# A change to a kernel

A Trainium2 kernel in Tile for eight cores. Each change is traced through the code before it is run; then its result is given, and at the end why.

## The inputs

From the reference program:

~~~python
D_MODEL = 2048
BATCH = 1
SEQ = 512
DEPTH = 1
HEAD_DIM = 64
N_HEADS_A = 16
N_HEADS_B = 16
N_KV_B = 2
REP_B = N_HEADS_B // N_KV_B
D_A = N_HEADS_A * HEAD_DIM
D_B = N_HEADS_B * HEAD_DIM
D_KV_B = N_KV_B * HEAD_DIM
D_MIX = D_A + D_B
IN_COLS = 3 * D_A + D_B + 2 * D_KV_B
N_ALIBI = N_HEADS_A + N_HEADS_B
DILATED_CFG = ((128, 1), (512, 4), (2048, 16))
SWA_WINDOW = 128
BLK = 128
D_FF = -(-(8 * D_MODEL) // (3 * 256)) * 256
EPS = 1e-6
kernel_name = "hybrid_dilated_swa_sink_alibi"
_drawn_inputs = setup_float32
def setup_float32(seed: int = 0) -> dict:
    key = jax.random.key(0)
    ks = jax.random.split(key, 12)
    f32 = jnp.float32
    x = jax.random.normal(ks[0], (BATCH, SEQ, D_MODEL), f32)
    attn_norm = 1.0 + 0.05 * jax.random.normal(ks[1], (DEPTH, D_MODEL), f32)
    w_in = jax.random.normal(ks[2], (DEPTH, D_MODEL, IN_COLS), f32) * D_MODEL ** -0.5
    sinks = 0.5 * jax.random.normal(ks[3], (DEPTH, N_HEADS_B), f32)
    out_norm_a = 1.0 + 0.05 * jax.random.normal(ks[4], (DEPTH, D_A), f32)
    out_norm_b = 1.0 + 0.05 * jax.random.normal(ks[5], (DEPTH, D_B), f32)
    w_out = jax.random.normal(ks[6], (DEPTH, D_MIX, D_MODEL), f32) * D_MIX ** -0.5
    ffn_norm = 1.0 + 0.05 * jax.random.normal(ks[7], (DEPTH, D_MODEL), f32)
    w_gate = jax.random.normal(ks[8], (DEPTH, D_MODEL, D_FF), f32) * D_MODEL ** -0.5
    w_up = jax.random.normal(ks[9], (DEPTH, D_MODEL, D_FF), f32) * D_MODEL ** -0.5
    w_down = jax.random.normal(ks[10], (DEPTH, D_FF, D_MODEL), f32) * D_FF ** -0.5
    final_norm = 1.0 + 0.05 * jax.random.normal(ks[11], (D_MODEL,), f32)
    return {"x": x, "attn_norm": attn_norm, "w_in": w_in, "sinks": sinks,
            "out_norm_a": out_norm_a, "out_norm_b": out_norm_b, "w_out": w_out,
            "ffn_norm": ffn_norm, "w_gate": w_gate, "w_up": w_up, "w_down": w_down,
            "final_norm": final_norm}
def setup_float32(seed=0):
    import zlib
    import numpy as np
    out = dict(_drawn_inputs(seed))
    spreads = {}
    factors = {}
    for name, (base, spread) in spreads.items():
        noise = np.random.default_rng([zlib.crc32(name.encode()), seed]).standard_normal(out[name].shape)
        drawn = base * np.exp(spread * noise) if base else spread * noise
        out[name] = __import__('jax').numpy.asarray(drawn.astype(out[name].dtype))
    for name, factor in factors.items():
        out[name] = (out[name] * factor).astype(out[name].dtype)
    return out
def setup_inputs():
    return {k: jnp.asarray(v).astype(jnp.bfloat16) for k, v in setup_float32(0).items()}
~~~

## The kernel

This version passes the check below. Parts that the changes do not touch are left out, as marked.

~~~python
import contextlib
import numpy as np
from concourse import mybir
import concourse.bass as bass
from concourse.masks import make_identity
ALL = ("core_a", "core_b", "hbm")
BF = mybir.dt.bfloat16
F32 = mybir.dt.float32
ACT = mybir.ActivationFunctionType
ALU = mybir.AluOpType
AX = mybir.AxisListType
ET = mybir.EngineType
# ... lines 13 to 15 left out
def input_shard_spec():
    return {
        "sinks": (None, ALL),
        "out_norm_a": (None, ALL),
        "out_norm_b": (None, ALL),
        "w_out": (None, None, ALL),
        "ffn_norm": (None, ALL),
        "w_gate": (None, None, ALL),
        "w_up": (None, None, ALL),
# ... lines 25 to 27 left out
def tables():
# ... lines 29 to 31 left out
    mult = ((dist <= 128).astype(np.float64) + (dist % 4 == 0) + (dist % 16 == 0)) * (dist >= 0)
    lnm = np.where(mult > 0, np.log(np.maximum(mult, 1e-9)), NEG).astype(np.float32)
# ... lines 34 to 36 left out
    sl = np.stack([[-sa[2 * c], -sa[2 * c + 1], -sb[2 * c], -sb[2 * c + 1]] for c in range(8)])
    return lnm, np.broadcast_to(sl[:, None, :], (8, 128, 4)).astype(np.float32).copy()
# ... lines 39 to 50 left out
def kernel(tc, ins, outs):
    nc = tc.nc
    G = [list(range(8))]
    x = ins["x"][0]
    w_in = ins["w_in"][0]
# ... lines 56 to 59 left out
    def after(later, earlier):
        tc.add_manual_dep(later.ins, earlier.ins.name,
                          mybir.DependencyInfo(mybir.DependencyClass.Sync, mybir.DependencyReason.DATA), reason="order")
    with contextlib.ExitStack() as st:
        st.enter_context(tc.manual_schedule(engines={ET.PE, ET.DVE, ET.Activation, ET.Pool, ET.SP}))
        pool = st.enter_context(tc.sbuf_pool(name="sb", bufs=1))
        rot = st.enter_context(tc.sbuf_pool(name="rot", bufs=3))
# ... lines 67 to 72 stand in the diff
        def bank(tag, shape, dt=F32):
            return psum.tile(shape, dt, tag=tag, name=tag, bufs=nbufs[tag])
        GX = pool.tile([128, 4, 8, 260], BF, name="GX")
        G2 = pool.tile([128, 4, 8, 258], BF, name="G2")
        AC = pool.tile([128, 2, 5, 8, 256], BF, name="AC")
        AR = pool.tile([128, 2, 4, 256], BF, name="AR")
        wd = pool.tile([128, 6, 8, 256], BF, name="wd")
        wdf = wd[:].rearrange("p j r f -> p (j r f)")
        xs = wdf[:, 0:8192].rearrange("p (t d) -> p t d", t=4)
        wkv = wdf[:, 8192:12288].rearrange("p (k c) -> p k c", k=16)
        xT = AC[:].rearrange("p h j r f -> p (h j r f)")[:, 0:8192].rearrange("p (k s) -> p k s", k=16)
        g2f = G2[:].rearrange("p t r f -> p (t r f)")
        X2 = GX[:].rearrange("p i r f -> p (i r f)")[:, 0:8256].rearrange("p (t r f) -> p t r f", t=4, r=8)
        cc = st.enter_context(
            tc.collective(replica_groups=G, shared_outs=[t[:] for t in (GX, G2, AC, AR)], sems=24)
        )
        sems = list(cc.sems)
        def bcast(dst, src, pattern, sizes=None):
            sem = sems.pop(0)
            inc = cc.remote_dma_broadcast_einops(dst.bitcast(F32), src.bitcast(F32), remote_sem=sem, repeat=pattern,
                                                 sizes=sizes)
            trig = cc.last_trigger
            cc.wait_inc(sem, inc, acquire=[dst])
            return trig
        xv = x.rearrange("(t p) d -> p t d", p=128)
        wA = [g2f[:, 2048 * i:2048 * i + 2048].rearrange("p (k c) -> p k c", k=16) for i in range(3)]
# ... lines 99 to 105 stand in the diff
        snk = pool.tile([128, 2], BF, name="snk")
        def ld_x(t):
            nc.sync.dma_start(out=xs[:, t, :], in_=xv[:, t, :])
        def ld_wa(kc):
            for i in range(3):
# ... lines 111 to 126 stand in the diff
        nc.sync.dma_start(out=snk[:], in_=ins["sinks"][:, :].to_broadcast([128, 2]))
        ld_wa(3)
        for kc in range(2):
            nc.sync.dma_start(out=wkv[:, 8 * kc:8 * kc + 8, :], in_=wv[:, 8 * kc:8 * kc + 8, 4096:4352])
# ... lines 131 to 143 stand in the diff
        def load_up_block(b, p, gate, names=("w_gate", "w_up")):
            lo, hi = 256 * b, min(704, 256 * b + 256)
            for n in names:
                w = p.tile([128, 16, hi - lo], BF, name=f"{n}{b}", bufs=1)
                wgu[n, b] = w
                for q in range(2):
                    d = nc.sync.dma_start(out=w[:, 8 * q:8 * q + 8, :],
                                          in_=ins[n][0].rearrange("(k p) c -> p k c", p=128)[:, 8 * q:8 * q + 8, lo:hi])
                    if gate is not None:
                        after(d, gate)
        warm = pool.tile([128, 512], BF, name="warm")
        nc.vector.memset(warm[:], 0.5)
        idb = pool.tile([128, 128], BF, name="idb")
        make_identity(nc, idb[:])
        idf = pool.tile([128, 128], F32, name="idf")
        make_identity(nc, idf[:])
        onf = pool.tile([128, 128], F32, name="onf")
        nc.vector.memset(onf[:], 1.0)
        onb = pool.tile([128, 1], BF, name="onb")
# ... lines 163 to 169 stand in the diff
            w = int(np.prod(dst.shape[1:]))
            nc.gpsimd.tensor_scalar(out=dst, in0=src, scalar1=1.0 / n, scalar2=EPS, op0=ALU.mult, op1=ALU.add)
            nc.gpsimd.tensor_tensor(out=dst, in0=dst, in1=mhalf[:, 0:w], op=ALU.pow)
        def bc_rows(dst, rstd, n):
            ps = bank("S", [128, 128 * n])
            for t in range(n):
                dg = rot.tile([128, 128], F32, name="dg")
                nc.vector.tensor_scalar(out=dg[:], in0=idf[:], scalar1=rstd[:, t:t + 1], scalar2=None, op0=ALU.mult)
                nc.tensor.matmul(ps[:, t * 128:(t + 1) * 128], onf[:], dg[:], start=True, stop=True)
            nc.scalar.copy(out=dst, in_=ps[:])
        nc.gpsimd.iota(dist, pattern=[[-1, 512]], base=384, channel_multiplier=1,
                       allow_small_or_imprecise_dtypes=True)
        mA = [attn.tile([128, 512], F32, name=f"mA{h}") for h in range(2)]
        mB = [attn.tile([128, 256], F32, name=f"mB{h}") for h in range(2)]
        nsk = pool.tile([128, 2], F32, name="nsk")
        LB0 = [attn.tile([128, 129], F32, name=f"LBz{h}") for h in range(2)]
        LB = [[attn.tile([128, 257], F32, name=f"LB{h}{i}") for i in range(2)] for h in range(2)]
        def biases():
            nc.vector.tensor_scalar(out=nsk[:], in0=snk[:], scalar1=-1.0, scalar2=None, op0=ALU.mult)
            for h in range(2):
                nc.vector.tensor_copy(out=LB0[h][:, 128:129], in_=nsk[:, h:h + 1])
                for i in range(2):
                    nc.vector.tensor_copy(out=LB[h][i][:, 256:257], in_=nsk[:, h:h + 1])
                nc.vector.scalar_tensor_tensor(out=mA[h][:], in0=dist, scalar=slc[:, h:h + 1], in1=lnm,
                                               op0=ALU.mult, op1=ALU.add)
                nc.gpsimd.tensor_scalar(out=mB[h][:], in0=dist[:, 256:512], scalar1=slc[:, 2 + h:3 + h], scalar2=None,
                                        op0=ALU.mult)
                nc.gpsimd.affine_select(out=mB[h][:], in_=mB[h][:], compare_op=ALU.is_ge, fill=NEG, base=128,
                                        pattern=[[-1, 256]], channel_multiplier=1)
                nc.gpsimd.affine_select(out=mB[h][:], in_=mB[h][:], compare_op=ALU.is_ge, fill=NEG, base=-1,
                                        pattern=[[1, 256]], channel_multiplier=-1)
        ssq = pool.tile([128, 4, 4], F32, name="ssq")
        rstd1 = pool.tile([128, 4], F32, name="rstd1")
        r1bc = attn.tile([128, 512], F32, name="r1bc")
        qT, kT, vA = [attn.tile([128, 512], BF, name=n) for n in ("qTa", "kTa", "vA")]
        qTb, kTb = [attn.tile([128, 512], BF, name=n) for n in ("qTb", "kTb")]
        vB = attn.tile([128, 256], BF, name="vB")
        acc = {}
        def x_tr(t, kh):
            def f():
                tp = bank("PT", [128, 8, 128], BF)
                for k in range(8):
                    nc.tensor.transpose(tp[:, k, :], xs[:, t, (8 * kh + k) * 128:(8 * kh + k + 1) * 128], idb[:])
                nc.vector.tensor_tensor(out=xT[:, 8 * kh:8 * kh + 8, t * 128:(t + 1) * 128], in0=tp[:],
                                        in1=gcb[:, 8 * kh:8 * kh + 8].unsqueeze(2).to_broadcast([128, 8, 128]),
                                        op=ALU.mult)
# ... lines 216 to 222 stand in the diff
            ts = slice(2 * hf, 2 * hf + 2)
            if n == 1:
                rstd_from(rstd1[:, ts], ssq[:, ts, 0], D)
            else:
                nc.vector.reduce_sum(out=rstd1[:, ts], in_=ssq[:, ts, 0:n], axis=AX.X)
                rstd_from(rstd1[:, ts], rstd1[:, ts], D)
        def qkv_a(kc, hf):
# ... lines 230 to 236 stand in the diff
                    nc.tensor.matmul(qk[:, 0, :], wA[0][:, k, :], r, start=k == 0, stop=k == 15, skip_group_check=True)
                    nc.tensor.matmul(qk[:, 1, :], wA[1][:, k, :], r, start=False, stop=k == 15, skip_group_check=True)
                    for t in range(2):
                        nc.tensor.matmul(v[:, t, :], xT[:, k, 256 * hf + t * 128:256 * hf + (t + 1) * 128],
                                         wA[2][:, k, :], start=(k == 0 and t == 0), stop=k == 15,
                                         skip_group_check=True)
                if kc == 3:
                    hs = slice(256 * hf, 256 * hf + 256)
                    nc.vector.scalar_tensor_tensor(out=qT[:, hs], in0=qk[:, 0, :], scalar=0.125, in1=r1bc[:, hs],
                                                   op0=ALU.mult, op1=ALU.mult)
                    nc.vector.tensor_tensor(out=kT[:, hs], in0=qk[:, 1, :], in1=r1bc[:, hs], op=ALU.mult)
                    for t in range(2):
                        nc.scalar.mul(vA[:, 256 * hf + t * 128:256 * hf + (t + 1) * 128], v[:, t, :],
                                      rstd1[:, 2 * hf + t:2 * hf + t + 1])
            return f
        wg = acf[:, 12288:14336].rearrange("p (k i c) -> p k i c", k=16, i=2)
        vTb = acf[:, 14336:14848]
        def kv_prep(kc):
# ... lines 255 to 292 stand in the diff
                    k0 = 0 if is_a else max(0, t - 1)
                    nb = t + 1 - k0
                    nk = nb * 128
                    nm = rot.tile([128, 2], F32, name="nm", bufs=4)
                    ss = rot.tile([128, 2], F32, name="ss", bufs=4)
                    sps, Ls, Ps = [], [], []
                    for h in range(2):
                        hp = slice(64 * h, 64 * h + 64)
                        sp = bank("S", [128, 512])
                        nc.tensor.matmul(sp[:, 0:nk], q[hp, t * 128:(t + 1) * 128], k[hp, k0 * 128:k0 * 128 + nk],
                                         start=True, stop=True)
# ... lines 304 to 310 stand in the diff
                            bias, init, ne = mB[h][:, 256 - nk:256], nsk[:, h:h + 1], nk + 1
                        nc.vector.tensor_tensor_reduce(out=L[:, 0:nk], in0=sps[h][:, 0:nk], in1=bias, scale=-1.0,
                                                       scalar=init, op0=ALU.add, op1=ALU.min,
                                                       accum_out=nm[:, h:h + 1])
                        P = attn.tile([128, 513], BF, name="P", bufs=4)
                        nc.scalar.activation(out=P[:, 0:ne], in_=L[:, 0:ne], func=ACT.Exp, bias=nm[:, h:h + 1],
                                             scale=-1.0, accum_out=ss[:, h:h + 1])
                        Ps.append(P)
                    st8[t] = (k0, nb, nk, Ps, ss)
                return f
            def s1b(t):
                def f():
                    k0, nb, nk, Ps, ss = st8[t]
                    nc.vector.reciprocal(out=ss[:], in_=ss[:])
                    Pns = []
                    for h in range(2):
                        Pn = attn.tile([128, 512], BF, name="Pn", bufs=4)
                        nc.vector.tensor_scalar(out=Pn[:, 0:nk], in0=Ps[h][:, 0:nk], scalar1=ss[:, h:h + 1],
                                                scalar2=None, op0=ALU.mult)
                        Pns.append(Pn)
                    st8[t] = (k0, nb, nk, Pns)
                return f
            def s2(t):
                def f():
                    k0, nb, nk, Ps = st8[t]
                    pt = bank("PT", [128, 2, nk], BF)
                    for h in range(2):
                        for b in range(nb):
                            nc.tensor.transpose(pt[:, h, b * 128:(b + 1) * 128], Ps[h][:, b * 128:(b + 1) * 128], idb[:])
                    pts = attn.tile([128, 2, 512], BF, name="pts", bufs=2)
                    nc.vector.tensor_copy(out=pts[:, 0, 0:nk], in_=pt[:, 0, :])
                    nc.scalar.copy(out=pts[:, 1, 0:nk], in_=pt[:, 1, :])
                    st8[t] = (k0, nb, pts)
                return f
            def s3(t):
                def f():
                    k0, nb, pts = st8[t]
                    if t % 2 == 0:
                        st8["sq"] = attn.tile([128, 256], BF, name="sq", bufs=2)
                        st8["sd"] = attn.tile([128, 2, 130], BF, name="sd", bufs=4)
                    sq, sd = st8["sq"], st8["sd"]
                    po = bank("po", [128, 128])
                    for h in range(2):
                        hp = slice(64 * h, 64 * h + 64)
                        for b in range(nb):
                            kb = k0 + b
                            vv = (v[:, kb * 128 + 64 * h:kb * 128 + 64 * h + 64] if is_a
                                  else v[:, kb * 64:kb * 64 + 64])
                            nc.tensor.matmul(po[hp, :], vv, pts[:, h, b * 128:(b + 1) * 128], start=b == 0,
                                             stop=b == nb - 1)
                    i = t % 2
                    nc.scalar.activation(out=sq[:, 128 * i:128 * i + 128], in_=po[:], func=ACT.Square)
                    nc.vector.tensor_scalar(out=sd[:, i, 0:128], in0=po[:], scalar1=gc[:, gcol:gcol + 1], scalar2=None,
                                            op0=ALU.mult)
                return f
            def s4():
                sq, sd = st8["sq"], st8["sd"]
                pq = bank("po", [128, 2])
                for i in range(2):
                    nc.tensor.matmul(pq[:, i:i + 1], sq[:, 128 * i:128 * i + 128], onb[:], start=True, stop=True)
                nc.scalar.copy(out=sd[:, :, 128:130].bitcast(F32).rearrange("p t o -> p (t o)"), in_=pq[:])
                gw = GX[:, go + hf, :, :]
                trig[is_a, hf] = bcast(gw, sd[:].rearrange("p t f -> p (t f)"), "R p f -> S p R f")
            return {"s1": s1, "s1b": s1b, "s2": s2, "s3": s3, "s4": s4}
        x1 = pool.tile([128, 4, 256], F32, name="x1")
        rab = pool.tile([128, 2, 4], F32, name="rab")
        def w_out(hf):
            st8 = {}
            def part(t, i):
                def f():
                    if t % 2 == 0:
                        st8[i] = bank("mm", [128, 2, 256])
                    for r in range(8):
                        o = 130 * (t % 2)
                        nc.tensor.matmul(st8[i][:, t % 2, :], GX[:, 2 * i + hf, r, o:o + 128], wo[:, 8 * i + r, :], start=r == 0,
                                         stop=r == 7)
                return f
            def stats(i):
                def f():
                    for t in (2 * hf, 2 * hf + 1):
                        o = 130 * (t % 2) + 128
                        nc.vector.reduce_sum(out=rab[:, i, t:t + 1],
                                             in_=GX[:, 2 * i + hf, :, o:o + 2].bitcast(F32).rearrange("p r o -> p (r o)"), axis=AX.X)
                    ts = slice(2 * hf, 2 * hf + 2)
                    rstd_from(rab[:, i, ts], rab[:, i, ts], 1024)
                return f
            def fin_a(t):
                def f():
                    nc.vector.scalar_tensor_tensor(out=x1[:, t, :], in0=st8[0][:, t % 2, :], scalar=rab[:, 0, t:t + 1],
                                                   in1=xo[:, t, :], op0=ALU.mult, op1=ALU.add)
                return f
            def finx(t):
                def f():
                    x1b = rot.tile([128, 256], BF, name="x1b", bufs=2)
                    nc.vector.scalar_tensor_tensor(out=x1b[:], in0=st8[1][:, t % 2, :], scalar=rab[:, 1, t:t + 1],
                                                   in1=x1[:, t, :], op0=ALU.mult, op1=ALU.add)
                    st8["x", t] = x1b
                return f
            def fint(t):
# ... lines 410 to 440 stand in the diff
            for t in (2 * hf, 2 * hf + 1):
                nc.vector.reduce_sum(out=rstd2[:, t:t + 1],
                                     in_=G2[:, t, :, 256:258].bitcast(F32).rearrange("p r o -> p (r o)"), axis=AX.X)
# ... lines 444 to 450 stand in the diff
            def mm(i, k0):
# ... lines 452 to 458 stand in the diff
                                         start=k == 0, stop=k == 15)
                return f
# ... lines 461 to 475 stand in the diff
                    g, u = gs[0:64, 0, :], gs[0:64, 1, :]
                nc.scalar.activation(out=sl[0:n], in_=g, func=ACT.Silu)
                nc.vector.tensor_tensor(out=ac[0:n], in0=sl[0:n], in1=u, op=ALU.mult)
                if j < 5:
                    bcast(AC[:, hf, j, :, :], ac[:], "R p f -> S p R f")
                else:
                    bcast(AR[:, hf, :, :], ac[0:64], "R (a b) f -> S (R a) b f", {"a": 16, "b": 4})
            ps = [mm(0, 0), mm(0, 8)] + ([mm(1, 0), mm(1, 8)] if j < 5 else [])
            last = ps.pop()
            return ps + [lambda: (last(), fin())]
        s3 = pool.tile([128, 4, 258], BF, name="s3")
        rf = pool.tile([128, 4], F32, name="rf")
        def down(t, lp, wd):
            pd = bank("mm", [128, 256])
            ts = slice((t % 2) * 128, (t % 2) * 128 + 128)
            for j in range(5):
                for r in range(8):
                    nc.tensor.matmul(pd[:], AC[:, t // 2, j, r, ts], wd[:, j, r, :], start=(j == 0 and r == 0), stop=False)
            for b in range(4):
# ... lines 495 to 501 stand in the diff
        def finish(t, lp):
            nc.vector.reduce_sum(out=rf[:, t:t + 1],
                                 in_=X2[:, t, :, 256:258].bitcast(F32).rearrange("p r o -> p (r o)"),
                                 axis=AX.X)
            rstd_from(rf[:, t:t + 1], rf[:, t:t + 1], D)
            ot = lp.tile([128, 8, 256], BF, name="ot")
            nc.vector.tensor_scalar(out=ot[:], in0=X2[:, t, :, 0:256], scalar1=rf[:, t:t + 1],
                                    scalar2=None, op0=ALU.mult)
            nc.sync.dma_start(out=out[t * 128:(t + 1) * 128, :], in_=ot[:].rearrange("p r c -> p (r c)"))
        def dummy(n):
            def f():
                ps = bank("po", [128, 512])
                for _ in range(n):
                    nc.tensor.matmul(ps[:], warm[:, 0:128], warm[:], start=True, stop=True)
# ... lines 516 to 651 stand in the diff
            if t > 0:
                finish(t - 1, lp)
        finish(3, lp)
~~~

## The check

Each version is built for the chip and then run in the instruction-level simulator with its race detector on. The run must end, and the outputs must be finite and agree with the reference within bounds. A version can fail by a data race, a semaphore race, a deadlock, NaN or inf, wrong values, a read of memory that it has not written, or a refusal by the build. The simulator fills memory that was never written with NaN and refuses most reads of bytes that still belong to an earlier tile. Tile gives a tile its slot at its first write; tiles of one tag take their slots in the order in which the code first writes them, while other ready work may be reordered; a deadlock over slots is found when the kernel is built.

## Change 1, to the kernel above

~~~diff
--- before.py
+++ after.py
@@ -67,6 +67,7 @@
         attn_cm = tc.sbuf_pool(name="attn", bufs=1, side="right")
         attn = attn_cm.__enter__()
         psum = st.enter_context(tc.psum_pool(name="ps", bufs=1))
+        upl = st.enter_context(tc.sbuf_pool(name="upl", bufs=2))
         early_cm = tc.sbuf_pool(name="early", bufs=1)
         early = early_cm.__enter__()
         nbufs = {"mm": 3, "S": 2, "PT": 2, "po": 1}
@@ -99,7 +100,8 @@
         acf = AC[:].rearrange("p h j r f -> p (h j r f)")
         wA.append(acf[:, 10240:12288].rearrange("p (k c) -> p k c", k=16))
         wv = w_in.rearrange("(k p) c -> p k c", p=128)
-        gains = early.tile([20, 128], BF, name="gains")
+        gains = early.tile([16, 128], BF, name="gains")
+        gain2 = early.tile([4, 128], BF, name="gain2")
         aux = AR[:].rearrange("p h b f -> p (h b f)").bitcast(F32)
         lnm, dist = aux[:, 0:512], aux[:, 512:1024]
         slc = pool.tile([128, 4], F32, name="slc")
@@ -111,16 +113,14 @@
                 nc.sync.dma_start(out=wA[i][:, 4 * kc:4 * kc + 4, :],
                                   in_=wv[:, 4 * kc:4 * kc + 4, bass.ds(pid * 128 + 1024 * i, 128)])
         nc.scalar.dma_start(out=gains[0:16, :], in_=ins["attn_norm"][0].rearrange("(k p) -> k p", p=128))
-        nc.scalar.dma_start(out=gains[16:17, :], in_=ins["out_norm_a"][:, :])
-        nc.scalar.dma_start(out=gains[17:18, :], in_=ins["out_norm_b"][:, :])
-        nc.scalar.dma_start(out=gains[18:20, :], in_=ins["ffn_norm"][0].rearrange("(k p) -> k p", p=128))
+        nc.scalar.dma_start(out=gain2[0:1, :], in_=ins["out_norm_a"][:, :])
+        nc.scalar.dma_start(out=gain2[1:2, :], in_=ins["out_norm_b"][:, :])
+        nc.scalar.dma_start(out=gain2[2:4, :], in_=ins["ffn_norm"][0].rearrange("(k p) -> k p", p=128))
         ld_x(0)
         ld_x(1)
         pid = nc.sync.partition_id()
         ld_wa(0)
-        ld_x(2)
         ld_wa(1)
-        ld_x(3)
         ld_wa(2)
         nc.sync.dma_start(out=lnm, in_=lnm_d[:, :])
         nc.sync.dma_start(out=slc[:], in_=sl_d[bass.ds(pid, 1), :, :].rearrange("o p f -> (o p) f"))
@@ -131,13 +131,16 @@
         for kc in range(2):
             nc.sync.dma_start(out=wA[3][:, 8 * kc:8 * kc + 8, :],
                               in_=wv[:, 8 * kc:8 * kc + 8, bass.ds(pid * 128 + 3072, 128)])
+        ld_x(2)
+        ld_x(3)
         wo = pool.tile([128, 16, 256], BF, name="wo")
         xo = pool.tile([128, 4, 256], BF, name="xo")
         gf = pool.tile([128, 256], BF, name="gf")
-        def ld_wo():
+        def ld_wo(gate):
             for q in range(2):
-                nc.sync.dma_start(out=wo[:, 8 * q:8 * q + 8, :],
-                                  in_=ins["w_out"][0].rearrange("(k p) c -> p k c", p=128)[:, 8 * q:8 * q + 8, :])
+                d = nc.sync.dma_start(out=wo[:, 8 * q:8 * q + 8, :],
+                                      in_=ins["w_out"][0].rearrange("(k p) c -> p k c", p=128)[:, 8 * q:8 * q + 8, :])
+                after(d, gate)
             nc.sync.dma_start(out=xo[:], in_=xv[:, :, bass.ds(pid * 256, 256)])
             nc.sync.dma_start(out=gf[:], in_=ins["final_norm"][:].rearrange("(o c) -> o c", o=1).to_broadcast([128, 256]))
         wgu = {}
@@ -163,7 +166,7 @@
         nc.vector.memset(onb[:], 1.0)
         mhalf = pool.tile([128, 4], F32, name="mhalf")
         nc.vector.memset(mhalf[:], -0.5)
-        gc = pool.tile([128, 20], F32, name="gc")
+        gc = pool.tile([128, 4], F32, name="gc")
         gcb = pool.tile([128, 16], BF, name="gcb")
         mhs = pool.tile([128, 1], F32, name="mhs")
         def rstd_from(dst, src, n):
@@ -216,7 +219,7 @@
             return f
         def x_sq(t, q, n):
             w = D // n
-            junk = rot.tile([128, 2048], BF, name="junk", bufs=1)
+            junk = acf[:, 14848:16896]
             nc.scalar.activation(out=junk[:, 0:w], in_=xs[:, t, q * w:(q + 1) * w], func=ACT.Square,
                                  accum_out=ssq[:, t, q:q + 1])
         def x_rstd(hf, n):
@@ -230,7 +233,7 @@
             def f():
                 if kc == 0:
                     acc["qk", hf] = bank("mm", [128, 2, 256])
-                    acc["v", hf] = bank("po" if hf else "mm", [128, 2, 128])
+                    acc["v", hf] = bank("mm", [128, 2, 128])
                 qk, v = acc["qk", hf], acc["v", hf]
                 for k in range(4 * kc, 4 * kc + 4):
                     r = xT[:, k, 256 * hf:256 * hf + 256]
@@ -255,38 +258,43 @@
             ks = slice(8 * kc, 8 * kc + 8)
             for i in range(2):
                 nc.gpsimd.tensor_copy(out=wg[:, ks, i, :], in_=wkv[:, ks, bass.ds(grp * 64 + 128 * i, 64)])
-        def kv(c):
+        def kv(c, hf):
             def f():
+                hs = slice(256 * hf, 256 * hf + 256)
                 if c == 0:
-                    acc["kv"] = bank("mm", [128, 512])
+                    acc["kv"] = bank("mm", [128, 256])
                 p = acc["kv"]
-                for k in range(4 * c, 4 * c + 4):
-                    nc.tensor.matmul(p[:], wg[:, k, :, :].rearrange("p a b -> p (a b)"), xT[:, k, :], start=k == 0,
+                for k in range(8 * c, 8 * c + 8):
+                    nc.tensor.matmul(p[:], wg[:, k, :, :].rearrange("p a b -> p (a b)"), xT[:, k, hs], start=k == 0,
                                      stop=k == 15)
-                if c == 3:
-                    nc.vector.tensor_tensor(out=kTb[0:64, :], in0=p[0:64, :], in1=r1bc[0:64, :], op=ALU.mult)
-                    nc.vector.tensor_tensor(out=vTb[64:128, :], in0=p[64:128, :], in1=r1bc[64:128, :], op=ALU.mult)
-                    nc.vector.tensor_copy(out=kTb[64:128, :], in_=kTb[0:64, :])
+                if c == 1:
+                    nc.scalar.copy(out=vTb[64:128, hs], in_=p[64:128, :])
+                    nc.vector.tensor_tensor(out=kTb[0:64, hs], in0=p[0:64, :], in1=r1bc[0:64, hs], op=ALU.mult)
+                    nc.vector.tensor_copy(out=kTb[64:128, hs], in_=kTb[0:64, hs])
             return f
-        def vb():
-            tp = bank("PT", [128, 4, 64], BF)
-            for t in range(4):
-                nc.tensor.transpose(tp[:, t, :], vTb[64:128, t * 128:(t + 1) * 128], idb[64:128, 64:128])
-            nc.scalar.copy(out=vB[:].rearrange("p (t f) -> p t f", t=4), in_=tp[:])
-        def q_b(c):
+        def vb(hf):
+            tp = bank("PT", [128, 2, 64], BF)
+            for i in range(2):
+                t = 2 * hf + i
+                nc.tensor.transpose(tp[:, i, :], vTb[64:128, t * 128:(t + 1) * 128], idb[64:128, 64:128])
+            for i in range(2):
+                t = 2 * hf + i
+                nc.scalar.mul(vB[:, t * 64:(t + 1) * 64], tp[:, i, :], rstd1[:, t:t + 1])
+        def q_b(c, hf):
             def f():
+                hs = slice(256 * hf, 256 * hf + 256)
                 if c == 0:
-                    acc["qb"] = bank("mm", [128, 512])
-                for k in range(4 * c, 4 * c + 4):
-                    nc.tensor.matmul(acc["qb"][:], wA[3][:, k, :], xT[:, k, :], start=k == 0, stop=k == 15)
-                if c == 3:
-                    nc.vector.scalar_tensor_tensor(out=qTb[:], in0=acc["qb"][:], scalar=0.125, in1=r1bc[:],
+                    acc["qb"] = bank("mm", [128, 256])
+                for k in range(8 * c, 8 * c + 8):
+                    nc.tensor.matmul(acc["qb"][:], wA[3][:, k, :], xT[:, k, hs], start=k == 0, stop=k == 15)
+                if c == 1:
+                    nc.vector.scalar_tensor_tensor(out=qTb[:, hs], in0=acc["qb"][:], scalar=0.125, in1=r1bc[:, hs],
                                                    op0=ALU.mult, op1=ALU.mult)
             return f
         trig = {}
         def attention(is_a, hf):
             q, k, v = (qT, kT, vA) if is_a else (qTb, kTb, vB)
-            go, gcol = (0, 16) if is_a else (2, 17)
+            go, gcol = (0, 0) if is_a else (2, 1)
             st8 = {}
             def s1(t):
                 def f():
@@ -304,7 +312,7 @@
                         sps.append(sp)
                     for h in range(2):
                         if is_a:
-                            L = attn.tile([128, 512], F32, name="L", bufs=4)
+                            L = attn.tile([128, 512], F32, name="L", bufs=3)
                             bias, init, ne = mA[h][:, 512 - nk:512], 3e38, nk
                         else:
                             L = LB0[h] if t == 0 else LB[h][t % 2]
@@ -410,31 +418,25 @@
                 def f():
                     x1b = st8["x", t]
                     s2 = rot.tile([128, 258], BF, name="s2", bufs=4)
-                    junk = rot.tile([128, 2048], BF, name="junk", bufs=1)
+                    junk = rot.tile([128, 256], BF, name="junk", bufs=2)
                     nc.scalar.activation(out=junk[:, 0:256], in_=x1b[:], func=ACT.Square,
                                          accum_out=s2[:, 256:258].bitcast(F32))
                     tp = bank("PT", [128, 256], BF)
                     for c in range(2):
                         nc.tensor.transpose(tp[:, c * 128:(c + 1) * 128], x1b[:, c * 128:(c + 1) * 128], idb[:])
-                    nc.vector.tensor_scalar(out=s2[:, 0:128], in0=tp[:, 0:128], scalar1=gc[:, 18:19],
+                    nc.vector.tensor_scalar(out=s2[:, 0:128], in0=tp[:, 0:128], scalar1=gc[:, 2:3],
                                             scalar2=None, op0=ALU.mult)
-                    nc.vector.tensor_scalar(out=s2[:, 128:256], in0=tp[:, 128:256], scalar1=gc[:, 19:20],
+                    nc.vector.tensor_scalar(out=s2[:, 128:256], in0=tp[:, 128:256], scalar1=gc[:, 3:4],
                                             scalar2=None, op0=ALU.mult)
                     trig["x1", t] = bcast(G2[:, t, :, :], s2[:], "R p f -> S p R f")
                 return f
             def finr(t):
                 nc.vector.scalar_tensor_tensor(out=x1[:, t, :], in0=st8[1][:, t % 2, :], scalar=rab[:, 1, t:t + 1],
                                                in1=x1[:, t, :], op0=ALU.mult, op1=ALU.add)
-            def fin():
-                finx(a)()
-                finx(b)()
-                fint(a)()
-                fint(b)()
-                finr(a)
-                finr(b)
             a, b = 2 * hf, 2 * hf + 1
             return {"A": [part(a, 0), part(b, 0)], "SA": stats(0), "FA": [fin_a(a), fin_a(b)], "SB": stats(1),
-                    "B": [part(a, 1), part(b, 1)], "F": fin}
+                    "B": [part(a, 1), part(b, 1)], "X": [finx(a), finx(b)], "T": [fint(a), fint(b)],
+                    "R": lambda: (finr(a), finr(b))}
         rstd2 = pool.tile([128, 4], F32, name="rstd2")
         r2bc = pool.tile([128, 2, 256], F32, name="r2bc")
         def up_stats(hf):
@@ -444,7 +446,7 @@
             ts = slice(2 * hf, 2 * hf + 2)
             rstd_from(rstd2[:, ts], rstd2[:, ts], D)
             bc_rows(r2bc[:, hf, :], rstd2[:, ts], 2)
-        def up(j, hf, lp, wr):
+        def up(j, hf):
             st8 = {}
             def rhs(k):
                 return G2[:, 2 * hf:2 * hf + 2, k // 2, (k % 2) * 128:(k % 2) * 128 + 128]
@@ -452,7 +454,7 @@
                 def f():
                     if i == 0 and k0 == 0:
                         st8["p"] = bank("mm", [128, 2, 256] if j < 5 else [128, 1, 256])
-                    w = wr if j == 5 else wgu[("w_gate", "w_up")[i], j // 2]
+                    w = wgu["wr"] if j == 5 else wgu[("w_gate", "w_up")[i], j // 2]
                     for k in range(k0, k0 + 8):
                         lw = w[:, k, :] if j == 5 else w[:, k, (j % 2) * 128:(j % 2) * 128 + 128]
                         nc.tensor.matmul(st8["p"][:, i, :].rearrange("p (t f) -> p t f", t=2), lw, rhs(k),
@@ -461,15 +463,15 @@
             def fin():
                 p = st8["p"]
                 n = 128 if j < 5 else 64
-                sl = lp.tile([128, 256], BF, name="sl")
-                ac = lp.tile([128, 256], BF, name="ac", bufs=3)
+                sl = upl.tile([128, 256], BF, name="sl")
+                ac = upl.tile([128, 256], BF, name="ac", bufs=3)
                 if j < 5:
-                    gs = lp.tile([128, 2, 256], F32, name="gs")
+                    gs = upl.tile([128, 2, 256], F32, name="gs")
                     nc.vector.tensor_tensor(out=gs[:], in0=p[:],
                                             in1=r2bc[:, hf:hf + 1, :].to_broadcast([128, 2, 256]), op=ALU.mult)
                     g, u = gs[:, 0, :], gs[:, 1, :]
                 else:
-                    gs = lp.tile([128, 2, 256], F32, name="gs")
+                    gs = upl.tile([128, 2, 256], F32, name="gs")
                     nc.vector.tensor_tensor(out=gs[0:64, 0, :], in0=p[0:64, 0, :], in1=r2bc[0:64, hf, :], op=ALU.mult)
                     nc.vector.tensor_tensor(out=gs[0:64, 1, :], in0=p[64:128, 0, :], in1=r2bc[64:128, hf, :],
                                             op=ALU.mult)
@@ -495,7 +497,7 @@
                 nc.tensor.matmul(pd[:], AR[:, t // 2, b, ts], wd[:, 5, b, :], start=False, stop=b == 3)
             x2 = lp.tile([128, 256], F32, name="x2")
             nc.vector.tensor_tensor(out=x2[:], in0=pd[:], in1=x1[:, t, :], op=ALU.add)
-            junk = rot.tile([128, 2048], BF, name="junk", bufs=1)
+            junk = rot.tile([128, 256], BF, name="junk", bufs=2)
             nc.scalar.activation(out=junk[:, 0:256], in_=x2[:], func=ACT.Square, accum_out=s3[:, t, 256:258].bitcast(F32))
             nc.vector.tensor_tensor(out=s3[:, t, 0:256], in0=x2[:], in1=gf[:], op=ALU.mult)
             bcast(X2[:, t, :, :], s3[:, t, :], "R p f -> S p R f")
@@ -516,136 +518,160 @@
             return f
         grp = nc.gpsimd.partition_id() // 4
         dummy(6)()
-        gps = bank("S", [128, 20], BF)
-        nc.tensor.transpose(gps[:], gains[:], idb[0:20, 0:20])
-        nc.vector.tensor_copy(out=gcb[:], in_=gps[:, 0:16])
-        nc.vector.tensor_copy(out=gc[:], in_=gps[:])
+        gps = bank("S", [128, 16], BF)
+        nc.tensor.transpose(gps[:], gains[:], idb[0:16, 0:16])
+        nc.vector.tensor_copy(out=gcb[:], in_=gps[:])
         x_tr(0, 0)()
         x_sq(0, 0, 1)
+        x_tr(0, 1)()
         x_tr(1, 0)()
-        x_tr(0, 1)()
         x_sq(1, 0, 1)
         x_tr(1, 1)()
         x_rstd(0, 1)
+        gps2 = bank("S", [128, 4], BF)
+        nc.tensor.transpose(gps2[:], gain2[:], idb[0:4, 0:4])
+        nc.vector.tensor_copy(out=gc[:], in_=gps2[:])
+        dummy(2)()
+        qkv_a(0, 0)()
+        dummy(2)()
+        qkv_a(1, 0)()
+        bc_rows(r1bc[:, 0:256], rstd1[:, 0:2], 2)
+        dummy(2)()
+        qkv_a(2, 0)()
+        biases()
+        dummy(2)()
+        qkv_a(3, 0)()
         kv_prep(0)
         kv_prep(1)
-        qkv_a(0, 0)()
-        x_tr(2, 0)()
-        x_tr(2, 1)()
-        x_sq(2, 0, 1)
-        qkv_a(1, 0)()
-        bc_rows(r1bc[:, 0:256], rstd1[:, 0:2], 2)
-        x_tr(3, 0)()
-        x_tr(3, 1)()
-        x_sq(3, 0, 1)
-        x_rstd(1, 1)
-        qkv_a(0, 1)()
-        qkv_a(2, 0)()
-        biases()
-        qkv_a(1, 1)()
-        qkv_a(3, 0)()
         A = [attention(True, h) for h in range(2)]
         B = [attention(False, h) for h in range(2)]
+        w0, w1 = w_out(0), w_out(1)
         def S(X, n, t):
             X[t // 2][n](t)()
         S(A, "s1", 0)
-        bc_rows(r1bc[:, 256:512], rstd1[:, 2:4], 2)
-        qkv_a(2, 1)()
         S(A, "s1", 1)
+        dummy(2)()
         S(A, "s1b", 0)
-        qkv_a(3, 1)()
         S(A, "s2", 0)
-        S(A, "s1", 2)
         S(A, "s1b", 1)
-        kv(0)()
+        kv(0, 0)()
         S(A, "s3", 0)
         S(A, "s2", 1)
-        kv(1)()
-        S(A, "s1", 3)
-        S(A, "s1b", 2)
+        kv(1, 0)()
         S(A, "s3", 1)
-        kv(2)()
+        vb(0)
+        q_b(0, 0)()
         A[0]["s4"]()
-        S(A, "s2", 2)
-        S(A, "s1b", 3)
-        kv(3)()
-        S(A, "s3", 2)
-        S(A, "s2", 3)
-        q_b(0)()
-        q_b(1)()
-        S(A, "s3", 3)
-        vb()
-        q_b(2)()
-        q_b(3)()
-        A[1]["s4"]()
-        ld_wo()
-        load_up_block(0, pool, None)
-        load_up_block(1, pool, trig[True, 0], ("w_gate",))
-        load_up_block(1, pool, trig[True, 1], ("w_up",))
-        w0, w1 = w_out(0), w_out(1)
+        q_b(1, 0)()
+        ld_wo(trig[True, 0])
         S(B, "s1", 0)
+        x_tr(2, 0)()
         S(B, "s1", 1)
         S(B, "s1b", 0)
         S(B, "s2", 0)
-        S(B, "s1", 2)
+        x_tr(2, 1)()
         S(B, "s1b", 1)
+        S(B, "s3", 0)
+        S(B, "s2", 1)
+        x_sq(2, 0, 1)
+        x_tr(3, 0)()
+        x_tr(3, 1)()
+        S(B, "s3", 1)
+        qkv_a(0, 1)()
+        B[0]["s4"]()
+        x_sq(3, 0, 1)
+        x_rstd(1, 1)
+        load_up_block(0, pool, trig[False, 0])
+        qkv_a(1, 1)()
         w0["SA"]()
         w0["A"][0]()
-        S(B, "s3", 0)
-        S(B, "s2", 1)
-        S(B, "s1", 3)
-        S(B, "s1b", 2)
-        S(B, "s3", 1)
         w0["A"][1]()
-        S(B, "s2", 2)
-        B[0]["s4"]()
-        S(B, "s1b", 3)
         w0["FA"][0]()
         w0["FA"][1]()
+        bc_rows(r1bc[:, 256:512], rstd1[:, 2:4], 2)
+        qkv_a(2, 1)()
+        qkv_a(3, 1)()
+        S(A, "s1", 2)
+        kv(0, 1)()
+        w0["SB"]()
+        w0["B"][0]()
+        w0["B"][1]()
+        w0["X"][0]()
+        w0["X"][1]()
+        S(A, "s1b", 2)
+        kv(1, 1)()
+        w0["T"][0]()
+        w0["T"][1]()
+        S(A, "s2", 2)
+        S(A, "s1", 3)
+        q_b(0, 1)()
+        w0["R"]()
+        S(A, "s3", 2)
+        S(A, "s1b", 3)
+        vb(1)
+        q_b(1, 1)()
+        S(A, "s2", 3)
+        S(B, "s1", 2)
+        S(A, "s3", 3)
+        S(B, "s1b", 2)
+        S(B, "s1", 3)
+        A[1]["s4"]()
+        load_up_block(1, pool, trig["x1", 1], ("w_gate",))
+        load_up_block(1, pool, trig[True, 1], ("w_up",))
+        S(B, "s2", 2)
+        S(B, "s1b", 3)
+        up_stats(0)
+        U = {(j, h): up(j, h) for h in range(2) for j in range(6)}
+        u = U[0, 0]
+        u[0]()
+        S(B, "s3", 2)
+        S(B, "s2", 3)
+        u[1]()
+        S(B, "s3", 3)
+        nc.scalar.activation(out=mhs[:], in_=onf[:, 0:1], func=ACT.Silu)
+        u[2]()
+        B[1]["s4"]()
+        early_cm.__exit__(None, None, None)
+        attn_cm.__exit__(None, None, None)
+        lp = st.enter_context(tc.sbuf_pool(name="lp", bufs=2, side="right", reuse_waits="tile"))
+        wgu["wr"] = wr = lp.tile([128, 16, 128], BF, name="wr", bufs=1)
+        u[3]()
         w1["SA"]()
         w1["A"][0]()
-        S(B, "s3", 2)
-        S(B, "s2", 3)
-        S(B, "s3", 3)
-        nc.scalar.activation(out=mhs[:], in_=onf[:, 0:1], func=ACT.Silu)
         w1["A"][1]()
         w1["FA"][0]()
         w1["FA"][1]()
-        B[1]["s4"]()
-        w0["SB"]()
-        w0["B"][0]()
-        w0["B"][1]()
-        w0["F"]()
-        early_cm.__exit__(None, None, None)
-        attn_cm.__exit__(None, None, None)
-        lp = st.enter_context(tc.sbuf_pool(name="lp", bufs=2, side="right", reuse_waits="tile"))
-        wr = lp.tile([128, 16, 128], BF, name="wr", bufs=1)
+        for f in U[1, 0]:
+            f()
         w1["SB"]()
-        for f in w1["B"]:
-            f()
-        w1["F"]()
+        w1["B"][0]()
+        w1["B"][1]()
+        w1["X"][0]()
+        w1["X"][1]()
+        u = U[2, 0]
+        u[0]()
+        w1["T"][0]()
+        w1["T"][1]()
+        w1["R"]()
+        u[1]()
+        u[2]()
+        u[3]()
         load_up_block(2, lp, trig["x1", 3])
-        dummy(6)()
-        up_stats(0)
-        for j in range(2):
-            for f in up(j, 0, lp, wr):
-                f()
         nc.gpsimd.tensor_copy(out=wr[:, :, 0:64], in_=wgu["w_gate", 2][:, :, 128:192])
         nc.gpsimd.tensor_copy(out=wr[:, :, 64:128], in_=wgu["w_up", 2][:, :, 128:192])
         wdv = ins["w_down"][0].rearrange("(r f) c -> r f c", r=8)
         for r in range(8):
             d = nc.sync.dma_start(out=wd[:, 0:5, r, :], in_=wdv[r, 0:640, :].rearrange("(j p) c -> p j c", p=128))
-            after(d, trig["x1", 3])
         for r in range(8):
             d = nc.sync.dma_start(out=wd[16 * r:16 * r + 16, 5, 0:4, :],
                                   in_=wdv[r, 640:704, :].rearrange("(a b) c -> a b c", b=4))
-        for j in range(2, 6):
-            for f in up(j, 0, lp, wr):
+        for j in range(3, 6):
+            for f in U[j, 0]:
                 f()
             if j == 4:
                 up_stats(1)
         for j in range(6):
-            for f in up(j, 1, lp, wr):
+            for f in U[j, 1]:
                 f()
         for t in range(4):
             down(t, lp, wd)
~~~

### Trace

1. Hunks in order.
- New left pool `upl`, bufs 2, opened before `early`.
- `gains` becomes [16,128]; new `gain2` [4,128] takes the other three gain loads.
- `ld_x(2)` and `ld_x(3)` move after the `wA[3]` loads; `ld_wo` takes a gate.
- `gc` becomes [128,4]; `junk` in `x_sq` becomes `acf[:, 14848:16896]`.
- `v` always uses tag `mm`; `kv`, `vb` and `q_b` are split by `hf`; columns 16/17 become 0/1; `L` bufs go 4 to 3.
- `junk` in rot becomes 256 wide, bufs 2; columns 18/19 become 2/3; `fin` splits into X, T, R.
- `up` loses `lp` and `wr`, using `upl` and `wgu["wr"]`.
- The main sequence is reordered: half 0 runs ahead, half 1 follows; the `wd` gate goes.

2. Gains. `gain2` rows 0, 1 and 2:4 are written by three DMAs, and all four are read by `nc.tensor.transpose(gps2[:], gain2[:], idb[0:4, 0:4])`. The output is bf16 [128,4] in tag `S`, copied to `gc`. Old 16, 17, 18, 19 map to 0, 1, 2, 3, and `gcol` and `fint` match. `gc` is first read in `s3`, long after. Closed.

3. The new scratch. AC has 2·5·8·256 = 20480 columns. `xT` is 0:8192, `wA[3]` 10240:12288, `wg` 12288:14336, `vTb` 14336:14848, `junk` 14848:16896. These are disjoint. Nothing reads `junk`. It later receives the half-1 broadcasts at j = 2 (14336 to 16384) and j = 3. Those come after all `x_sq` calls in program order, and `bcast` names `acquire=[dst]`, so local uses of the bytes precede their acquisition.

4. Does an early `up(0,0)` overwrite `xT` still in use? Its broadcast hits AC columns 0:2048. It is issued in `u[3]`, after `q_b(1,1)`, the last `xT` reader. The destination is acquired through `acquire=[dst]` on every core running this same order, so a fast peer goes through the same handshake as in the other broadcasts. G2 likewise: `wA[0..2]` occupy 0:6144, and `w0["T"]` broadcasts into slots 0 and 1 (0:4128). `qkv_a(3,1)`, the last reader, precedes `w0["T"]`. AR holds `lnm` and `dist`, read only in `biases()`; its broadcasts are j = 5. No early write is found.

5. Half-0 arithmetic. `kv(0,0)` runs k 0..7 and `kv(1,0)` k 8..15; start is at 0, stop at 15. The tile [128,256] F32 uses 1 KiB of one bank. `vTb` now holds unscaled values; is the norm lost? No: `nc.scalar.mul(vB[...], tp[:, i, :], rstd1[:, t:t + 1])` scales after the transpose, when partitions are tokens. `kTb` still multiplies `r1bc[0:64, hs]`. For half 0 `r1bc[:, 0:256]` precedes `kv(1,0)`; for half 1 `bc_rows` precedes `qkv_a(3,1)`, `kv(1,1)` and `q_b(1,1)`. `x_rstd(1,1)` precedes that `bc_rows`.

6. Attention reads. A at t = 0, 1 needs tokens up to 255, all from `qkv_a(3,0)`. A at t = 2 starts after `qkv_a(3,1)`. B at t = 2 has k0 = 1 and reads `kTb` 128:384, with `kv(1,1)` and `q_b(1,1)` already issued; `vb(1)` precedes `S(B, "s3", 2)`. For each t the order s1, s1b, s2, s3 holds, and s4 follows both tiles of a half.

7. Slots of `mm` (3). `qkv_a(0,1)` takes two, `w0["A"]` the third; `FA` frees that one and `qkv_a(3,1)` the pair. `kv(0,1)` plus `w0["B"]` make two; `kv(1,1)` frees one; `q_b(0,1)` makes two again until `R`. `U[0,0]` holds one and is finished by `u[3]` before `w1["A"]`. `w1["B"]` plus `U[2,0]` make two. The maximum is three, and each release is issued before the next need.

8. Other tags. `S` (2): s1 takes two and consumes both; `bc_rows` one. `po` (1): `s3`, `s4` and `dummy` are each finished inside one call. `P` (4): A s1 0 and 1 fill it; both s1b calls precede B s1 0. `Pn` (4): A s1b 3 is followed by s2 3 before B s1b 2. `L` (3): each tile is freed by its own Exp in the same loop pass. `sd` has four tiles for four uses. `sq` (2): each s4 comes before a third tile. PSUM is 3+2+2+1 = 8 banks.

9. Late names. `U` is built before `wr` exists; is `wgu["wr"]` missing? The lookup is inside `f`, run only for j = 5, after both Pool copies into `wr`. Block 1 is loaded before `U[2,0]`, block 2 before `U[4,0]`. For j < 5 the list has four entries, matching `u[0]` to `u[3]`. Gates `trig[True,0]`, `trig[False,0]`, `trig["x1",1]` and `trig[True,1]` are set before use, so SP waits only on earlier triggers.

10. Removed wd gate. `wd` aliases `xs` and `wkv`; their last readers, `x_sq(3,0,1)` and `kv_prep`, are earlier and tracked by tile overlap. The SP queue also passes `load_up_block(2, ..., trig["x1", 3])` first.

11. Semaphores. Broadcasts: 4 attention + 4 x1 + 12 up + 4 down = 24, equal to `sems=24`. All cores share one order.

12. Space per partition while `attn` is open. `pool`: GX 16640, G2 16512, AC 40960, AR 4096, wd 24576, wo/xo/gf 10752, four weight blocks 32768, warm and identities 2304, x1/r2bc/s3 8208, small tiles about 500; near 157300. rot: dg 1536, x1b 1024, s2 2176, junk 1024, nm/ss 256; 6016. upl: 1024 + 1536 + 4096 = 6656. early: 512. attn: masks 6144, LB tiles 5312, r1bc 2048, q/k/v 5632, L 6144, P 4224, Pn 4096, pts 4096, sq 1024, sd 2176; 40896. The total is about 211400. The Trainium skill on SBUF leaves about 208 KiB usable. It fits by some 1.6 KB; left-out lines could hold more tiles, so this margin stays open.

13. PSUM engines. In `kv`, ACT reads partitions 64:128 while DVE reads 0:64 of one bank. The Trainium skill on PSUM says different quadrants of a bank may be accessed together, and dependencies on one tile are tracked besides. Only ACT and DVE read PSUM here; no Pool operand touches it.

14. Weighing. No printed line gives a failure. The riskiest new access is the half-0 `up` broadcast over `xT`, closed by `q_b(1,1)` being issued before it and by `acquire=[dst]`. The remaining doubt is the narrow SBUF margin. The forecast is that it passes.

Verdict before the run: it passes the check (chance of passing: 77 in 100).

### Result

The version failed with a data race.

~~~text
concourse.bass_interp.WorkerRaceCondition: Worker process crashed during simulation: 1 (exit code 1), 2 (exit code 1), 3 (exit code 1), 4 (exit code 1), 5 (exit code 1), 6 (exit code 1), 7 (exit code 1), 8 (exit code 1)
Worker 1 raised bass_rust.RaceCondition: Multi-core race on G2_115: prior op issued by core 0, current op issued by core 1 (detected on core 0)
WRITE(G2_115) without proper synchronization with prior op READ(G2_115) which is core 0 PE instruction #467, but this WRITE is only synchronized with core 0 PE instructions through #466.
Prior Instruction I-2320 :  PE Ldweights in=[dt.bfloat16@G2_115_set+512:[[8256, 128], [1, 128]]] tile_size=(128, 128) tile_position=(0, 0)  layer=timed_kernel
Current Instruction I-795 :  PL RemoteDMABroadcastHostgenTriggerAnt wait:S[Activation_88]>=35 out=[dt.float32@G2_115_set:[[4128, 128], [1, 1032]]] in=[dt.float32@s2_787_set:[[129, 128], [1, 129]]] contiguous_bytes=516 remote_sem=103 remote_sem_name=collective_2_88 local_sem_update=SyncUpdate(sync_type='semaphore', id=140, ant_name='DMAHOSTGEN3_88', update_mode='sem-add-imm', update_value=16, update_reg=None) src_stride_d=0 src_stride_i=262144 src_stride_j=0 dst_stride_s=516 dst_stride_i=262144 dst_stride_j=0 dim_i=128 dim_j=1 dst_shared=False cce=0 cce_dtype=0 replica_group_size=8 port_peer_on [cut]
Prior Instruction Traceback:
File "kernel.py", line 585, in kernel
qkv_a(1, 1)()
File "kernel.py", line 240, in f
nc.tensor.matmul(qk[:, 0, :], wA[0][:, k, :], r, start=k == 0, stop=k == 15, skip_group_check=True)
Current Instruction Traceback:
File "kernel.py", line 603, in kernel
w0["T"][0]()
File "kernel.py", line 431, in f
trig["x1", t] = bcast(G2[:, t, :,
~~~

## Trying a fix

Core 1's `w0["T"][0]` writes `G2` while core 0's PE #467, the first Ldweights of `qkv_a(1, 1)`, reads `wA[0]` at 512 (k = 4). `acquire=[dst]` holds only local users. A peer is ordered by data: core 1 needs core 0's `B[0]["s4"]`, which covers PE only through #466. The new order issues that send before `qkv_a` 1 to 3 of half 1. It must follow `qkv_a(3, 1)`, since slots 0 and 1 reach column 4128, into `wA[2]`; its gated load moves too. The same slip awaits `xT`: `up(0, 0)` writes AC 0:2048 after needing only the peers' `w0["T"]` sends, which precede `q_b(0, 1)` and `q_b(1, 1)`. Moving `T` behind `q_b(1, 1)` covers those reads; moving `B[0]["s4"]` cannot, as `w0["B"]` consumes it earlier.

~~~diff
--- before.py
+++ after.py
@@ -579,8 +579,6 @@
         S(B, "s3", 1)
         qkv_a(0, 1)()
-        B[0]["s4"]()
         x_sq(3, 0, 1)
         x_rstd(1, 1)
-        load_up_block(0, pool, trig[False, 0])
         qkv_a(1, 1)()
         w0["SA"]()
@@ -592,4 +590,6 @@
         qkv_a(2, 1)()
         qkv_a(3, 1)()
+        B[0]["s4"]()
+        load_up_block(0, pool, trig[False, 0])
         S(A, "s1", 2)
         kv(0, 1)()
@@ -601,6 +601,4 @@
         S(A, "s1b", 2)
         kv(1, 1)()
-        w0["T"][0]()
-        w0["T"][1]()
         S(A, "s2", 2)
         S(A, "s1", 3)
@@ -611,4 +609,6 @@
         vb(1)
         q_b(1, 1)()
+        w0["T"][0]()
+        w0["T"][1]()
         S(A, "s2", 3)
         S(B, "s1", 2)
~~~

The `pq` matmuls now follow every `wA[0..2]` read, and the `T` transposes follow every `xT` read, so each peer's dependent write is ordered. The 24 sends and all space totals stay. `mm` still peaks at three, and `R` keeps its place; `po`, `PT` and `sq` have free slots at the new positions, and no further `x1b` tile is needed before `w0["T"]`. Later writes over `wA[3]`, `wg`, `vTb` and `GX` already depend on sends behind their readers. Left-out lines and the narrow SBUF margin remain the risk. Chance of passing: 87 in 100.

The patched version passed the check.

The pass confirms the combined patch; it was not run on a chip. No run tested the `B[0]["s4"]` move alone, so the `xT` race rests on the code. The patch cures the fault by issuing the reads before the sends that peers depend on. It gives up the overlap of `B[0]["s4"]`'s broadcast with `qkv_a(1, 1)` to `qkv_a(3, 1)`, and that of the `w0["T"]` broadcasts with `q_b(0, 1)` and `q_b(1, 1)`.

## Why change 1 failed

`cc.wait_inc` with `acquire=[dst]` delays only the declaring core's own later accesses; it tells no sender that a destination is free. That is settled for the tools, and the printed `bcast` adds no message back. A core that pushes therefore knows a peer's progress here only through the data it has consumed, from that peer or from a core that had itself consumed that peer's data. Before the change every `qkv_a` was issued ahead of `B[0]["s4"]`, and every `q_b` ahead of `w0["F"]`, so both sets of reads were covered by the sends.

On a chip the harm is real but timing-dependent (not run): core 0's PE can stand in `w0["A"]` for its own `wo` load while core 4 sends, and `qkv_a(2, 1)` then reads overwritten weights. The Trainium skill's overview calls unsynchronised access a real hazard.

The trace in hindsight. Step 4 went wrong: "`qkv_a(3,1)`, the last reader, precedes `w0["T"]`" is an order on one core only, and "a fast peer goes through the same handshake" was assumed. Listing what core 1 must have received from core 0 before `w0["T"]` would have ended at `B[0]["s4"]`.

The same step cleared `xT` falsely, and step 14 repeats that closure. No run reported this second race; the patched version removes it by issuing `w0["T"]` after `q_b(1, 1)`. Of the two, only `q_b(0, 1)` reads columns 0:2048, which `up(0, 0)` writes, so a place behind `q_b(0, 1)` would already order that write. Step 3 gives the same insufficient reason, local program order and `acquire=[dst]`, for `junk`; its conclusion holds because the half-1 `up` broadcasts need core 0's `w1["T"]` sends, which come after every `x_sq`. Step 11's common program order does not bound how far apart cores run.

To carry over. When a reordering moves local reads of a buffer that peers push into, find the last send from this core that the peer's push depends on, directly or through another core, and check that this send waits for work that is ordered behind every such read, as the `pq` matmuls are on PE; `acquire=` gives the sender no such order.
